# A change to a kernel

A Trainium2 kernel in Tile. Each change is traced through the code before it is run; then its result is given, and at the end why.

## The inputs

From the reference program:

~~~python
D_MODEL = 1024
BATCH = 1
SEQ = 256
DEPTH = 4
N_MIXERS = 4
N_HEADS = 8
HEAD_DIM = D_MODEL // N_HEADS
D_FF = 4 * D_MODEL
ROPE_THETA = 10000.0
NORM_EPS = 1e-6
NEG_INF = -1e30
NSA_KV_GROUPS = 2
NSA_HEADS_PER_GROUP = N_HEADS // NSA_KV_GROUPS
NSA_CMP_BLOCK = 32
NSA_CMP_STRIDE = 16
NSA_SEL_BLOCK = 64
NSA_SEL_TOPK = 16
NSA_WINDOW = 512
NSA_QBLOCK = 64
NSA_FORCE_BONUS = 1000.0
NSA_IN_DIM = N_HEADS * HEAD_DIM + 6 * NSA_KV_GROUPS * HEAD_DIM + 3 * N_HEADS
SB_QBLOCK = 128
CONV_WIDTH = 31
MOBA_BLOCK = 256
MOBA_TOPK = 3
MOBA_QBLOCK = 32
N_NSA = (DEPTH + 3) // 4
N_SB = (DEPTH + 2) // 4
N_CONV = (DEPTH + 1) // 4
N_MOBA = DEPTH // 4
kernel_name = 'hybrid_nsa_stickbreak_conformer_moba_trunk'
_drawn_inputs = setup_inputs
def setup_inputs(seed: int = 0) -> dict:
    key = jax.random.key(seed)
    keys = iter(jax.random.split(key, 32))
    def w(shape, fan_in):
        return jax.random.normal(next(keys), shape, jnp.float32) * (fan_in ** -0.5)
    def gain(shape):
        return 1.0 + 0.05 * jax.random.normal(next(keys), shape, jnp.float32)
    def small(shape, s):
        return s * jax.random.normal(next(keys), shape, jnp.float32)
    D, DH, L = D_MODEL, HEAD_DIM, NSA_CMP_BLOCK
    return {
        'x': jax.random.normal(next(keys), (BATCH, SEQ, D), jnp.float32),
        'attn_norm': gain((DEPTH, D)),
        'mlp_norm': gain((DEPTH, D)),
        'mlp_w_up': w((DEPTH, D, D_FF), D),
        'mlp_w_down': w((DEPTH, D_FF, D), D_FF),
        'nsa_w_in': w((N_NSA, D, NSA_IN_DIM), D),
        'nsa_q_norm': gain((N_NSA, DH)),
        'nsa_k_norm': gain((N_NSA, 3, DH)),
        'nsa_cmp_pos': small((N_NSA, 2, L, DH), 0.1),
        'nsa_w_cmp': w((N_NSA, 2, L, DH, DH), L * DH),
        'nsa_w_out': w((N_NSA, N_HEADS * DH, D), N_HEADS * DH),
        'sb_w_in': w((N_SB, D, 3 * N_HEADS * DH), D),
        'sb_w_out': w((N_SB, N_HEADS * DH, D), N_HEADS * DH),
        'conv_w_in': w((N_CONV, D, 2 * D), D),
        'conv_dw_w': w((N_CONV, CONV_WIDTH, D), CONV_WIDTH),
        'conv_dw_b': small((N_CONV, D), 0.02),
        'conv_ln_g': gain((N_CONV, D)),
        'conv_ln_b': small((N_CONV, D), 0.02),
        'conv_w_out': w((N_CONV, D, D), D),
        'moba_w_in': w((N_MOBA, D, 3 * N_HEADS * DH), D),
        'moba_q_norm': gain((N_MOBA, DH)),
        'moba_k_norm': gain((N_MOBA, DH)),
        'moba_w_out': w((N_MOBA, N_HEADS * DH, D), N_HEADS * DH),
    }
def setup_inputs(seed=0):
    import zlib
    import numpy as np
    out = dict(_drawn_inputs(seed))
    spreads = {}
    factors = {'nsa_q_norm': 3.948,
     'nsa_k_norm': 4.259,
     'conv_dw_b': 4.145,
     'conv_ln_g': 3.298,
     'conv_ln_b': 8.0,
     'moba_q_norm': 8.0,
     'moba_k_norm': 8.0}
    for name, (base, spread) in spreads.items():
        noise = np.random.default_rng([zlib.crc32(name.encode()), seed]).standard_normal(out[name].shape)
        drawn = base * np.exp(spread * noise) if base else spread * noise
        out[name] = __import__('jax').numpy.asarray(drawn.astype(out[name].dtype))
    for name, factor in factors.items():
        out[name] = (out[name] * factor).astype(out[name].dtype)
    return out
~~~

## The kernel

This version passes the check below. Parts that the changes do not touch are left out, as marked.

~~~python
import math
from contextlib import ExitStack
import numpy as np
import concourse.bass as bass
import concourse.tile as tile
from concourse import mybir
from concourse._compat import with_exitstack
F32 = mybir.dt.float32
F32R = mybir.dt.float32r
AF = mybir.ActivationFunctionType
ALU = mybir.AluOpType
AX = mybir.AxisListType
P = 128
S = 256
D = 1024
NT = S // P
KT = D // P
DFF = 4096
NH = 8
DH = 128
EPS = 1e-6
SCALE = DH ** -0.5
NEG = -1e30
CW = 31
NEG_SUM = -1e20
CU = 288
SUMS = ((0, 1, 2, 3), (4, 5), (6, 7))
CONV_PLAN = (
# ... lines 29 to 37 left out
EARLY = 1
LATE = 8
STEPS = ((0, 1), (1, 1), (2, 2), (4, 2), (6, 2))
TURNS = (6,)
UNITS = ((4, 0), (4, 1)) + tuple((h, t) for t in range(2) for h in range(5, 8))
M1 = 3
LAG = 1
UPF = 2
FIRST = 4
NSA_CHUNKS = (
# ... lines 48 to 54 left out
NSA_BASE = {"q": 0, "kc": 1024, "vc": 1280, "ks": 1536, "vs": 1792, "kw": 2048, "vw": 2304, "gates": 2560}
# ... lines 56 to 58 left out
def trunk(ctx: ExitStack, tc: tile.TileContext, A: dict, out: bass.AP):
    nc = tc.nc
    const = ctx.enter_context(tc.tile_pool(name="const", bufs=1))
    rawp = ctx.enter_context(tc.tile_pool(name="rawp", bufs=3))
    hlp = ctx.enter_context(tc.tile_pool(name="hlp", bufs=8))
    act = ctx.enter_context(tc.tile_pool(name="act", bufs=2))
    sm = ctx.enter_context(tc.tile_pool(name="sm", bufs=4))
    ps = ctx.enter_context(tc.tile_pool(name="ps", bufs=2, space=bass.MemoryType.PSUM))
    def bank(tag, name):
        return ps.tile([P, 512], F32, tag=tag, bufs=4 if tag == "B" else 2, name=name)
    def start_norm(i):
        n = Norm()
        n.g = gains[:, i]
        n.xT = act.tile([P, KT, 2, NT, P], F32R, tag="aT", name="xT")
        n.s2 = act.tile([P, S], F32, tag="s2", name="s2")
        return n
    def split(hi, lo, src):
        a = nc.scalar.copy(hi, src)
        return a, nc.vector.tensor_sub(lo, src, hi.bitcast(F32))
    def prep(n, m):
        gain_split(n, m)
        squares(n, m)
    def gain_split(n, m):
        hi = n.xT[:, m, 0].rearrange("p t c -> p (t c)")
        lo = n.xT[:, m, 1].rearrange("p t c -> p (t c)")
        nc.scalar.mul(hi, xr[:, m], n.g[:, m:m + 1])
        nc.vector.scalar_tensor_tensor(lo, xr[:, m], n.g[:, m:m + 1], hi.bitcast(F32), op0=ALU.mult, op1=ALU.subtract)
    def squares(n, m):
        if m == 0:
            nc.scalar.activation(n.s2, xr[:, m], AF.Square)
        else:
            sq = act.tile([P, S], F32, tag="sq", name="sq")
            nc.scalar.activation(sq, xr[:, m], AF.Square)
            nc.vector.tensor_add(n.s2, n.s2, sq)
    def token_stats(n, tag):
        o = bank(tag, "ms")
        for t in range(NT):
            nc.tensor.matmul(o[:, 2 * t:2 * t + 2], lhsT=n.s2[:, t * P:(t + 1) * P], rhs=mean[:, 0:2], start=t == 0,
                             stop=t == NT - 1, skip_group_check=True)
        n.me = sm.tile([P, NT], F32, tag="nme", name="nme")
        nc.vector.tensor_scalar(n.me, o[:, 0:2 * NT].rearrange("p (t c) -> p t c", c=2)[:, :, 0], EPS, None,
                                op0=ALU.add)
    def finish(m, o, n):
        nc.vector.tensor_add(xr[:, m], xr[:, m], o)
        prep(n, m)
    def rstd(n):
        r = sm.tile([P, NT], F32, tag="rstd", name="rstd")
        nc.gpsimd.tensor_tensor(r, n.me, nhalf[:, :NT], op=ALU.pow)
        return [r[:, t:t + 1] for t in range(NT)]
    def broadcast_rows(dst, cols, tag):
        o = bank(tag, "bc")
        for t in range(NT):
            nc.tensor.matmul(o[:, t * P:(t + 1) * P], lhsT=cols[t].to_broadcast([P, P]), rhs=ident, start=t == 0,
                             stop=t == NT - 1, skip_group_check=True)
        if dst is None:
            return o
        nc.scalar.copy(dst, o[:, :S])
    def piece(src, n, parts, before=None):
        raw = rawp.tile([P, 2048], F32, tag="raw", name="raw")
        w = n // parts
        if before is None:
            nc.sync.dma_start(raw[:, :n], src)
        got = []
        for i in range(parts):
            wh = hlp.tile([P, 1024], F32R, tag="wh", name="wh")
            wl = hlp.tile([P, 1024], F32R, tag="wl", name="wl")
            r = raw[:, i * w:(i + 1) * w]
            if before is not None:
                before()
                nc.sync.dma_start(r, src[:, i * w:(i + 1) * w])
            nc.scalar.copy(wh[:, :w], r)
            nc.vector.tensor_sub(wl[:, :w], r, wh[:, :w].bitcast(F32))
            got.append((wh, wl))
        return got
    def col_chunk(w, off, width, before=None, halves=(0, 1)):
        views = []
        for half in halves:
            n = 4 * width
            for wh, wl in piece(w[:, off + half * n:off + (half + 1) * n], n, 2, before):
                for k in range(2):
                    views.append((wh[:, k * width:(k + 1) * width], wl[:, k * width:(k + 1) * width]))
        return views
    waiting = []
    def flush():
        while waiting:
            waiting.pop(0)()
    def mm3(o, aT, kt, t, w, first, last):
        wh, wl = w
        nc.tensor.matmul(o, lhsT=aT[:, kt, 0, t, :], rhs=wh, start=first, stop=False)
        nc.tensor.matmul(o, lhsT=aT[:, kt, 0, t, :], rhs=wl, start=False, stop=False)
        nc.tensor.matmul(o, lhsT=aT[:, kt, 1, t, :], rhs=wh, start=False, stop=last)
    def proj(aT, views, width, tags):
        os_ = [bank(tag, "proj") for tag in tags]
        for kt in range(KT):
            if kt in TURNS and waiting:
                waiting.pop(0)()
            for t in range(NT):
                mm3(os_[t][:, :width], aT, kt, t, views[kt], kt == 0, kt == KT - 1)
        return os_
    def proj_T(aT, v, fs):
        os_ = [bank("B", "projT") for f in fs]
        for kt in range(KT):
            for o, f in zip(os_, fs):
                c = slice(f * P, (f + 1) * P)
                nc.tensor.matmul(o, lhsT=v[kt][0][:, c], rhs=aT[:, kt], start=kt == 0, stop=False)
                nc.tensor.matmul(o[:, :S], lhsT=v[kt][1][:, c], rhs=aT[:, kt, 0], start=False, stop=kt == KT - 1)
        return os_
    def mm3_T(o, w, aT, kt, first, last):
        wh, wl = w
        nc.tensor.matmul(o, lhsT=wh, rhs=aT[:, kt, 0], start=first, stop=False, skip_group_check=True)
        nc.tensor.matmul(o, lhsT=wh, rhs=aT[:, kt, 1], start=False, stop=False, skip_group_check=True)
        nc.tensor.matmul(o, lhsT=wl, rhs=aT[:, kt, 0], start=False, stop=last, skip_group_check=True)
    class Acc:
        def __init__(self):
            self.b = {}
        def add(self, m, w, aT, kt, first, last):
            if m // 2 not in self.b:
                self.b[m // 2] = bank("AC"[m // 4], f"acc{m // 2}")
            fs = slice(m * P, (m + 1) * P)
            mm3_T(self.tile(m), (w[0][:, fs], w[1][:, fs]), aT, kt, first and m % 2 == 0, last)
        def tile(self, m):
            return self.b[m // 2][:, (m % 2) * S:(m % 2 + 1) * S]
    class Out:
        def __init__(self, aT, w, n, early=4):
            self.aT, self.n = aT, n
            self.w, self.src = [], w
            self.acc = Acc()
            if early:
                self.load(range(early))
        def load(self, parts):
            for i in parts:
                self.w += piece(self.src[:, i * 2048:(i + 1) * 2048], 2048, 2)
        def go(self, kts, ms):
            last = KT - 1 in kts
            pairs = [(m, kt) for m in ms for kt in kts] if last else [(m, kt) for kt in kts for m in ms]
            for m, kt in pairs:
                self.acc.add(m, self.w[kt], self.aT, kt, kt == 0, kt == KT - 1)
                if kt == KT - 1:
                    finish(m, self.acc.tile(m), self.n)
    def mlp(i, n, nxt_i, side=None):
        with tc.tile_pool(name=f"mlp{i}", bufs=2) as mp:
# ... lines 200 to 204 left out
            rinv = sm.tile([P, NT], F32, tag="rinv", name="rinv")
            if final:
                xs = [mp.tile([P, D], F32, tag=f"xs{t}", bufs=1, name=f"xs{t}") for t in range(NT)]
            def stats():
                token_stats(n, "B")
                nc.vector.reciprocal(rinv, n.me)
                if final:
                    for t in range(NT):
                        for c in range(2):
                            pt = bank("B", "xt")
                            for k in range(4):
                                nc.tensor.transpose(pt[:, k * P:(k + 1) * P], xr[:, 4 * c + k, t * P:(t + 1) * P],
                                                    ident)
                            nc.scalar.copy(xs[t][:, c * 512:(c + 1) * 512], pt)
            def add(t, h):
                y = mp.tile([P, 512], F32, tag="y", name="y")
                moved = nc.scalar.mul(y, rows[t, h], rinv[:, t:t + 1])
                def go():
                    pt = bank("A", "yT")
                    for k in range(4):
                        nc.tensor.transpose(pt[:, k * P:(k + 1) * P], y[:, k * P:(k + 1) * P], ident)
                    x = xr[:, 4 * h:4 * h + 4, t * P:(t + 1) * P]
                    nc.vector.tensor_add(x, x, pt.rearrange("p (a b) -> p a b", b=P))
                    if t == NT - 1:
                        for k in range(4):
                            gain_split(nxt, 4 * h + k)
                waiting.append(go)
                return moved
            def up(j):
                v = col_chunk(A[f"up{i}"], j * 4096, 512)
                s = mp.tile([P, 4, S], F32, tag="s", name="s")
                os_ = []
                for f in range(4):
# ... lines 238 to 240 left out
                    b = mp.tile([P, S], F32, tag="b", name="b")
                    nc.scalar.copy(b, o[:, S:])
                    nc.vector.tensor_add(s[:, f], o[:, :S], b)
                q = mp.tile([P, 4, S], F32, tag="q", name="q")
                nc.vector.scalar_tensor_tensor(q, s, 0.0, s, op0=ALU.max, op1=ALU.mult)
                u = mp.tile([P, 4, 2, NT, P], F32R, tag="u", name="u")
# ... lines 247 to 249 left out
            def down(j):
# ... lines 251 to 254 left out
                for h in range(2):
                    sl = slice(h * 512, (h + 1) * 512)
                    for t in range(NT):
                        if j == 0:
                            rows[t, h] = bank("AC"[h], f"dn{t}{h}")
                        for k in range(4):
                            mm3(rows[t, h], u, k, t, (w[k][0][:, sl], w[k][1][:, sl]), j == 0 and k == 0,
# ... lines 262 to 264 left out
                        if final:
                            nc.vector.scalar_tensor_tensor(xs[t][:, sl], rows[t, h], rinv[:, t:t + 1], xs[t][:, sl],
                                                           op0=ALU.mult, op1=ALU.add)
                            nc.sync.dma_start(out[t * P:(t + 1) * P, sl], xs[t][:, sl])
                        else:
                            moved = add(t, h)
# ... lines 271 to 287 left out
    def gain_tables(eng, G, tabs, gains, gsw, n):
        st = rawp.tile([P, 2048], F32, tag="raw", name="tabs")
        g = st[:, :2 * n * DH].rearrange("p (i n d) -> p i n d", i=2, n=n)
        for i, a in enumerate((gains, gsw)):
            nc.sync.dma_start(g[:, i], bass.AP(tensor=a.tensor, offset=a.offset, ap=[[0, P], [DH, n], [1, DH]]))
        cs = st[:, 1024:].rearrange("p (t q i d) -> p t q i d", t=NT, q=2, i=2)
        nc.sync.dma_start(cs, tabs)
        for t in range(NT):
            for i in range(2):
                eng.tensor_tensor(G[:, t, i, 0], g[:, i, 0], cs[:, t, 0, i], op=ALU.mult)
                eng.tensor_tensor(G[:, t, i, 1:], g[:, i, 1:],
                                        cs[:, t, 1, i][:, None, :].to_broadcast([P, n - 1, DH]), op=ALU.mult)
    def swapped(a, nh):
        return bass.AP(tensor=a.tensor, offset=a.offset + 64, ap=[a.ap[0], [DH, nh], [-64, 2], [1, 64]])
    def head_scale(pool, v, nh, me, dst):
        sq = pool.tile([P, 4, DH], F32, tag="t2", bufs=3, name="sq")
        nc.scalar.activation(sq[:, :nh], v, AF.Square)
        ss = sm.tile([P, 4], F32, tag="ss", name="ss")
        nc.vector.tensor_reduce(ss[:, :nh], sq[:, :nh], axis=AX.X, op=ALU.add)
        nc.vector.tensor_scalar(ss[:, :nh], ss[:, :nh], me, None, op0=ALU.add)
        nc.gpsimd.tensor_tensor(dst, ss[:, :nh], nhalf[:, :nh], op=ALU.pow)
    def rope(pool, src, nh, g1, g2, shape4=None):
        m1 = pool.tile([P, 4, DH], F32, tag="m1", bufs=M1, name="m1")
        m2 = pool.tile([P, 4, DH], F32, tag="t2", bufs=3, name="m2")
        v = src.rearrange("p (h d) -> p h d", d=DH)
        if shape4 is None:
            nc.vector.tensor_tensor(m1[:, :nh], v, g1, op=ALU.mult)
            nc.vector.tensor_tensor(m2[:, :nh].rearrange("p h (a b) -> p h a b", b=64), swapped(src, nh),
                                    g2.rearrange("p h (a b) -> p h a b", b=64), op=ALU.mult)
        else:
            for i in range(2):
                h2 = slice(2 * i, 2 * i + 2)
                nc.vector.tensor_tensor(m1[:, h2], v[:, h2], g1[i], op=ALU.mult)
                nc.vector.tensor_tensor(m2[:, h2].rearrange("p h (a b) -> p h a b", b=64),
                                        swapped(src[:, 2 * i * DH:], 2),
                                        g2[i].rearrange("p h (a b) -> p h a b", b=64), op=ALU.mult)
        nc.vector.tensor_add(m1[:, :nh], m1[:, :nh], m2[:, :nh])
        return m1
    def normed(pool, src, nh, me):
        rs = sm.tile([P, 4], F32, tag="rs4", name="rs4")
        v = src.rearrange("p (h d) -> p h d", d=DH)
        head_scale(pool, v, nh, me, rs[:, :nh])
        qn = pool.tile([P, 4 * DH], F32, tag="t2", bufs=3, name="qn")
        nc.vector.tensor_tensor(qn[:, :nh * DH].rearrange("p (h d) -> p h d", d=DH), v,
                                rs[:, :nh, None].to_broadcast([P, nh, DH]), op=ALU.mult)
        return qn[:, :nh * DH]
    def head_eps(n):
        got = []
        for t in range(NT):
            e = sm.tile([P, 1], F32, tag="heps", name="heps")
            nc.vector.tensor_scalar(e, n.me[:, t:t + 1], DH * EPS, None, op0=ALU.mult)
            got.append(e)
        return got
    def nsa(n, first):
        aT = n.xT
        nxt = start_norm(4)
        with tc.tile_pool(name="nsa", bufs=1) as sp:
            G = sp.tile([P, NT, 2, 4, DH], F32, name="G")
            mks = sp.tile([P, 256], F32, name="mks")
            mk = sp.tile([P, 256], F32R, name="mk")
            diag2 = mk[:, None, :P].to_broadcast([P, 2, P])
            posT = sp.tile([P, 2, 32], F32, name="posT")
            qT = sp.tile([P, NH, S], F32, name="qT")
            kcat = sp.tile([P, 2, 544], F32, name="kcat")
            vv = sp.tile([P, NT, 2, 2, DH], F32, name="vv")
            gates = sp.tile([P, NT, NH, 3], F32, name="gates")
            rq = sp.tile([P, NT, NH], F32, name="rq")
            nrq = sp.tile([P, NT, NH], F32, name="nrq")
            vcmp = sp.tile([32, DH], F32, name="vcmp")
            nc.vector.memset(kcat[:, :, 256:288], 0.0)
            nc.vector.memset(vcmp, 0.0)
            oT = act.tile([P, KT, 2, NT, P], F32R, tag="aT", name="oT")
            with tc.tile_pool(name="nsw", bufs=2) as wp:
                he, rx, nrx = [], [], []
                def stats():
                    token_stats(n, "B")
                    he.extend(head_eps(n))
                    rx.extend(rstd(n))
                    for t in range(NT):
                        r_ = sm.tile([P, 1], F32, tag="nrx", name="nrx")
                        nc.vector.tensor_scalar(r_, rx[t], -1.0, None, op0=ALU.mult)
                        nrx.append(r_)
                def transpose_to(dsts, srcs):
                    def go():
                        pt = bank("B", "pt")
                        for i, s_ in enumerate(srcs):
                            nc.tensor.transpose(pt[:, i * P:(i + 1) * P], s_, ident)
                        for d_, (a, b) in dsts:
                            nc.scalar.copy(d_, pt[:, a * P:b * P].rearrange("p (a b) -> p a b", b=P))
                    waiting.append(go)
                def queries(t, src, h0, nh):
                    v = src.rearrange("p (h d) -> p h d", d=DH)
                    head_scale(wp, v, nh, he[t], rq[:, t, h0:h0 + nh])
                    nc.vector.tensor_scalar(nrq[:, t, h0:h0 + nh], rq[:, t, h0:h0 + nh], -1.0, None, op0=ALU.mult)
                    r = rope(wp, src, nh, G[:, t, 0, 0:1].to_broadcast([P, nh, DH]),
                             G[:, t, 1, 0:1].to_broadcast([P, nh, DH]))
                    transpose_to([(qT[:, h0:h0 + nh, t * P:(t + 1) * P], (0, nh))], [r[:, h] for h in range(nh)])
                kcT = wp.tile([P, 2, 2, S], F32, tag="kcT", bufs=1, name="kcT")
# ... lines 386 to 389 left out
                def chunk(ci):
# ... lines 391 to 400 left out
                    for t in range(NT):
# ... lines 402 to 405 left out
                        if ci == 0:
# ... lines 407 to 409 left out
                            vc = wp.tile([P, 2, DH], F32, tag="vc", name="vc")
# ... lines 411 to 413 left out
                        elif ci == 1:
                            kn = normed(wp, o, 4, he[t])
                            g1, g2 = ([G[:, t, i, 2 + k:3 + k].to_broadcast([P, 2, DH]) for k in range(2)]
                                      for i in range(2))
                            r = rope(wp, kn, 4, g1, g2, True)
                            base = 288 * t
                            transpose_to([(kcat[:, :, base:base + P], (0, 2)),
                                          (kcat[:, :, base + P:base + 2 * P], (2, 4))], [r[:, h] for h in range(4)])
                        elif ci == 2:
                            queries(t, o, 0, 4)
                        elif ci == 5:
                            queries(t, o[:, :384], 5, 3)
                        else:
                            g = ci - 3
                            nc.scalar.mul(vv[:, t, :, g], o[:, :256].rearrange("p (a b) -> p a b", b=P), rx[t])
                            if ci == 3:
                                gt = wp.tile([P, 24], F32, tag="gt", name="gt")
                                nc.scalar.activation(gt, o[:, 256:280], AF.Exp, scale=nrx[t])
                                nc.vector.tensor_scalar(gt, gt, 1.0, None, op0=ALU.add)
                                nc.vector.reciprocal(gates[:, t].rearrange("p a b -> p (a b)"), gt)
                            else:
                                queries(t, o[:, 256:384], 4, 1)
                def tables():
                    nc.sync.dma_start(mks, A["nsa_mask"])
                    nc.vector.tensor_copy(mk, mks)
                    nc.gpsimd.tensor_copy(identr, ident)
                    nc.sync.dma_start(posT, A["nsa_pos"])
                def compress():
                    for kv in range(2):
                        win = wp.tile([P, 960], F32, tag="win", bufs=1, name="win").rearrange(
                            "p (l g n) -> p l g n", g=2, n=15)
                        kc = kcT[:, kv]
                        for g in range(2):
                            src = bass.AP(tensor=kc.tensor, offset=kc.offset + g * S,
                                          ap=[kc.ap[0], [1, 32], [16, 15]])
                            nc.vector.tensor_tensor(win[:, :, g], src,
                                                    posT[:, kv, :, None].to_broadcast([P, 32, 15]), op=ALU.add)
                        pc = bank("B", "pc")
                        for hf in range(2):
                            raw = rawp.tile([P, 2048], F32, tag="raw", name="rawc")
                            nc.sync.dma_start(raw, A["nsa_cmp"][:, kv, hf * 2048:(hf + 1) * 2048])
                            for l in range(16):
                                ll = hf * 16 + l
                                nc.tensor.matmul(pc[:30, :DH], lhsT=win[:, ll].rearrange("p a b -> p (a b)"),
                                                 rhs=raw[:, l * DH:(l + 1) * DH], start=ll == 0, stop=ll == 31)
                        if kv == 0:
                            flush()
                            kk = wp.tile([32, DH], F32, tag="kk", bufs=1, name="kk")
                            nc.scalar.copy(kk[:30], pc[:30, :DH])
                            pt = bank("B", "pt")
                            nc.tensor.transpose(pt[:, :30], kk[:30], ident[:30, :30])
                            for g in range(2):
                                nc.scalar.copy(kcat[:, g, 256:286], pt[:, :30])
                        else:
                            nc.scalar.copy(vcmp[:30], pc[:30, :DH])
                def scores(h, t):
                    g = h // 4
                    w = (1 + t) * P
                    q = qT[:, h, t * P:(t + 1) * P]
                    r_, nr = rq[:, t, h:h + 1], nrq[:, t, h:h + 1]
                    mx = sm.tile([P, 3], F32, tag="mx", name="mx")
                    if t == 0:
                        s0 = bank("B", "sc")
                        nc.tensor.matmul(s0[:, 256:288], lhsT=identr, rhs=mk[:, P + 32 * g:][:, :32],
                                         start=True, stop=False, skip_group_check=True)
                        nc.tensor.matmul(s0[:, :256], lhsT=identr, rhs=diag2, start=False, stop=False,
                                         skip_group_check=True)
                        nc.tensor.matmul(s0[:, :288], lhsT=q, rhs=kcat[:, g, :288], start=False, stop=True,
                                         skip_group_check=True)
                        nc.vector.tensor_reduce(mx[:, 0:2], s0[:, :256].rearrange("p (a b) -> p a b", b=P),
                                                axis=AX.X, op=ALU.max)
                        views = [s0[:, :P], s0[:, P:256], s0[:, 256:288]]
                    else:
                        kb = kcat[:, g]
                        views = []
                        for br in range(2):
                            s0 = bank("B", f"sc{br}")
                            nc.tensor.matmul(s0[:, P:256], lhsT=identr, rhs=mk[:, :P], start=True, stop=False,
                                             skip_group_check=True)
                            if br == 0:
                                nc.tensor.matmul(s0[:, 256:288], lhsT=identr, rhs=mk[:, P + 64 + 32 * g:][:, :32],
                                                 start=False, stop=False, skip_group_check=True)
                                nc.tensor.matmul(s0[:, 256:288], lhsT=q, rhs=kb[:, 256:288], start=False, stop=False,
                                                 skip_group_check=True)
                                cmp_view = s0[:, 256:288]
                            rhs = bass.AP(tensor=kb.tensor, offset=kb.offset + br * P,
                                          ap=[kb.ap[0], [288, 2], [1, P]])
                            nc.tensor.matmul(s0[:, :256], lhsT=q, rhs=rhs, start=False, stop=True,
                                             skip_group_check=True)
                            nc.vector.tensor_reduce(mx[:, br:br + 1], s0[:, :256], axis=AX.X, op=ALU.max)
                            views.append(s0[:, :256])
                        views.append(cmp_view)
                    nc.vector.tensor_reduce(mx[:, 2:3], views[2], axis=AX.X, op=ALU.max)
                    nm = sm.tile([P, 3], F32, tag="nm", name="nm")
                    nc.vector.tensor_scalar(nm, mx, NEG_SUM, nr, op0=ALU.max, op1=ALU.mult)
                    pr = wp.tile([P, 544], F32, tag="pr", bufs=4, name="pr")
                    sums = sm.tile([P, 3], F32, tag="sums", name="sums")
                    for br, (a, b) in enumerate(((0, w), (w, 2 * w), (2 * w, 2 * w + 32))):
                        nc.scalar.activation(pr[:, a:b], views[br], AF.Exp, bias=nm[:, br:br + 1], scale=r_,
                                             accum_out=sums[:, br:br + 1])
                    co = sm.tile([P, 3], F32, tag="co", name="co")
                    nc.vector.tensor_scalar(co, sums, 1e-30, None, op0=ALU.max)
                    nc.vector.reciprocal(co, co)
                    nc.vector.tensor_mul(co, co, gates[:, t, h])
                    v = pr[:, :2 * w].rearrange("p (a b) -> p a b", a=2)
                    nc.vector.tensor_tensor(v, v, co[:, 0:2, None].to_broadcast([P, 2, w]), op=ALU.mult)
                    nc.vector.tensor_scalar(pr[:, 2 * w:2 * w + 32], pr[:, 2 * w:2 * w + 32], co[:, 2:3], None,
                                            op0=ALU.mult)
                    return pr
                def mix(h, t, pr):
                    g = h // 4
                    nb = 1 + t
                    w = nb * P
                    pp = bank("C", "pp")
                    for i in range(2 * nb):
                        nc.tensor.transpose(pp[:, i * P:(i + 1) * P], pr[:, i * P:(i + 1) * P], ident)
                    PT = wp.tile([P, 4, P], F32, tag="PT", bufs=3, name="PT")
                    nc.scalar.copy(PT[:, :2 * nb], pp[:, :2 * w].rearrange("p (a b) -> p a b", b=P))
                    po = bank("C", "po")
                    nc.tensor.transpose(po[:32, :P], pr[:, 2 * w:2 * w + 32], ident)
                    PTc = wp.tile([32, P], F32, tag="PTc", bufs=3, name="PTc")
                    nc.scalar.copy(PTc, po[:32, :P])
                    ov = po[:, P:256]
                    for k in range(2 * nb):
                        nc.tensor.matmul(ov, lhsT=vv[:, k % nb, k // nb, g], rhs=PT[:, k], start=k == 0, stop=False)
                    nc.tensor.matmul(ov, lhsT=vcmp, rhs=PTc, start=False, stop=True)
                    split(oT[:, h, 0, t], oT[:, h, 1, t], ov)
                def attend(units, first=None):
                    held = []
                    for i, (h, t) in enumerate(units):
                        if first and i in first:
                            first[i]()
                        held.append((h, t, scores(h, t)))
                        if i >= LAG:
                            mix(*held.pop(0))
                    for u in held:
                        mix(*u)
# ... lines 551 to 566 left out
    def stick(n):
        aT = n.xT
        nxt = start_norm(5)
        with tc.tile_pool(name="sb", bufs=1) as sp, tc.tile_pool(name="sbw", bufs=2) as wp:
            mkr = sp.tile([P, 384], F32R, name="mkr")
            tri = sp.tile([P, 2, P], F32, name="tri")
            st = wp.tile([P, 384], F32, tag="e", bufs=3, name="st")
            nc.sync.dma_start(st, A["sb_mask"])
            nc.vector.tensor_copy(mkr, st)
            nc.sync.dma_start(tri, A["sb_tri"])
            qT = sp.tile([P, NH, S], F32, name="qT")
            kT = sp.tile([P, NH, S], F32, name="kT")
            vv = sp.tile([P, NT, D], F32, name="vv")
            rbc = sp.tile([P, S], F32, name="rbc")
            rx = []
            def stats():
                token_stats(n, "C")
                rx.extend(rstd(n))
                broadcast_rows(rbc, rx, "C")
            oT = act.tile([P, KT, 2, NT, P], F32R, tag="aT", name="oT")
            def heads_T(col, dst, h0, scale):
# ... lines 588 to 590 left out
                for f in range(4):
# ... lines 592 to 596 left out
                    b = wp.tile([P, S], F32, tag="b", name="b")
                    nc.scalar.copy(b, o[:, S:])
                    nc.vector.tensor_add(b, o[:, :S], b)
                    nc.vector.scalar_tensor_tensor(dst[:, h0 + f], b, scale, rbc, op0=ALU.mult, op1=ALU.mult)
            def values(col, hf):
                v = col_chunk(A["sb_w"], col * 4096, 512)
                os_ = proj(aT, v, 512, "AC")
                for t in range(NT):
                    nc.scalar.mul(vv[:, t, hf * 512:(hf + 1) * 512], os_[t], rx[t])
            def weights(h):
                z = bank("B", "z")[:, :384]
                nc.tensor.matmul(z, lhsT=identr, rhs=mkr, start=True, stop=False, skip_group_check=True)
                nc.tensor.matmul(z[:, :S], lhsT=kT[:, h, :P], rhs=qT[:, h], start=False, stop=False,
                                 skip_group_check=True)
                nc.tensor.matmul(z[:, S:], lhsT=kT[:, h, P:], rhs=qT[:, h, P:], start=False, stop=True,
                                 skip_group_check=True)
                e = wp.tile([P, 384], F32, tag="e", bufs=3, name="e")
                nc.scalar.activation(e, z, AF.Abs)
                nc.scalar.activation(e, e, AF.Exp, scale=-1.0)
                nc.scalar.activation(e, e, AF.Ln, bias=1.0)
                s_ = wp.tile([P, 384], F32, tag="sp", bufs=3, name="sp_")
                nc.vector.scalar_tensor_tensor(s_, z, 0.0, e, op0=ALU.max, op1=ALU.add)
                nc.tensor.matmul(z[:, :S], lhsT=tri[:, 0], rhs=s_[:, :S], start=False, stop=False,
                                 skip_group_check=True)
                nc.tensor.matmul(z[:, P:S], lhsT=tri[:, 1], rhs=s_[:, S:], start=False, stop=False,
                                 skip_group_check=True)
                nc.tensor.matmul(z[:, S:], lhsT=tri[:, 0], rhs=s_[:, S:], start=False, stop=True,
                                 skip_group_check=True)
                a = wp.tile([P, 384], F32, tag="a", bufs=4, name="a")
                nc.scalar.activation(a, z, AF.Exp)
                return a
            def mix(h, a):
                ov = bank("B", "ov")
                hs = slice(h * DH, (h + 1) * DH)
                nc.tensor.matmul(ov[:, :S], lhsT=vv[:, 0, hs], rhs=a[:, :S], start=True, stop=False)
                nc.tensor.matmul(ov[:, P:S], lhsT=vv[:, 1, hs], rhs=a[:, S:], start=False, stop=True)
                split(oT[:, h, 0], oT[:, h, 1], ov[:, :S].rearrange("p (t c) -> p t c", c=P))
# ... lines 634 to 649 left out
    def taps_tile(ch):
        w = tapp.tile([P, 4, 2, P], F32, tag=f"taps{ch}", name=f"taps{ch}")
        nc.vector.tensor_tensor(w.rearrange("p g m (c q) -> p (g m c) q", q=32),
                                eye[:, None, :].to_broadcast([P, 32, 32]),
                                tp[:, ch, :, None].to_broadcast([P, 32, 32]), op=ALU.mult)
        taps[ch] = w
    def conv(n):
        aT = n.xT
        nxt = start_norm(6)
        with tc.tile_pool(name="cv", bufs=1) as sp, tc.tile_pool(name="cvw", bufs=2) as wp, \
                tc.tile_pool(name="cvd", bufs=2, space=bass.MemoryType.DRAM) as dp:
            cw = sp.tile([P, KT, 3], F32, name="cw")
            nc.sync.dma_start(cw, A["conv_small"])
            up = sp.tile([P, KT, CU], F32, name="upad")
            nc.vector.memset(up[:, :, :CW - 1], 0.0)
            nc.vector.memset(up[:, :, CW - 1 + S:], 0.0)
            ac = sp.tile([P, KT, S], F32, name="ac")
            rbc = sp.tile([P, S], F32, name="rbc")
            oT = act.tile([P, KT, 2, NT, P], F32R, tag="aT", name="oT")
            ust = {}
            def stack(ch):
                dr = dp.tile([P, CU], F32, tag="dr", name="dr")
                nc.sync.dma_start(dr, up[:, ch])
                n = 4 * CU - 4
                st = wp.tile([P, 4 * CU], F32, tag="st", name="st")
                nc.sync.dma_start(st[:, :n], bass.AP(tensor=dr.tensor, offset=dr.offset,
                                                     ap=[[1, 4], [4 * CU, 32], [1, n]]))
                ust[ch] = st
            def on_pe(ch):
                st = ust.pop(ch)
                for g in range(4):
                    o = bank("B", "cv")
                    for m in range(2):
                        nc.tensor.matmul(o[:, :S + 12], lhsT=taps[ch][:, g, m], rhs=st[:, g * CU + 16 * m:g * CU + 16 * m + S + 12],
# ... lines 684 to 691 left out
            su = sm.tile([P, NT, groups], F32, tag="su", name="su")
            s2 = sm.tile([P, NT, groups], F32, tag="su2", name="su2")
            nc_ = sm.tile([P, NT], F32, tag="ncm", name="ncm")
            def sums(i):
                chs = SUMS[i]
                w = len(chs) * P
                pts = [bank("AC"[t], "uT") for t in range(NT)]
                for k, ch in enumerate(chs):
                    for t in range(NT):
                        nc.tensor.transpose(pts[t][:, k * P:(k + 1) * P], ac[:, ch, t * P:(t + 1) * P], ident)
                def total(t):
                    nc.vector.tensor_reduce(su[:, t, i:i + 1], pts[t][:, :w], axis=AX.X, op=ALU.add)
                def square(t):
                    jk = wp.tile([P, 512], F32, tag="jk", name="jk")
                    nc.scalar.activation(jk[:, :w], pts[t][:, :w], AF.Square, bias=nc_[:, t:t + 1],
                                         accum_out=s2[:, t, i:i + 1])
# ... lines 708 to 716 left out
            def start_out(_):
                outs.append(Out(oT, A["conv_wo"], nxt, EARLY))
            def run(work):
                for kind, what in work:
                    {"stack": stack, "pe": on_pe, "sums": sums, "out": start_out}[kind](what)
            def gate(ch, o):
                ab = wp.tile([P, 2, S], F32, tag="ab", name="ab")
                nc.vector.tensor_tensor(ab, o.rearrange("p (a b) -> p a b", a=2),
                                        rbc[:, None, :].to_broadcast([P, 2, S]), op=ALU.mult)
                nc.scalar.activation(ab[:, 1], ab[:, 1], AF.Sigmoid)
                nc.vector.tensor_mul(up[:, ch, CW - 1:CW - 1 + S], ab[:, 0], ab[:, 1])
                run(CONV_PLAN[ch])
            ahead = [col_chunk(A["conv_w"], 0, 512)]
            for c in range(4):
                v = ahead.pop(0)
                if c < 3:
                    ahead.append(col_chunk(A["conv_w"], (c + 1) * 4096, 512))
                os_ = [bank("B", "ab") for f in range(2)]
                def products(f, kts):
                    for i in range(2):
                        fs = slice((2 * i + f) * P, (2 * i + f + 1) * P)
                        for kt in kts:
                            for m, (wi, xi) in enumerate(((0, 0), (0, 1), (1, 0))):
                                nc.tensor.matmul(os_[f][:, i * S:(i + 1) * S], lhsT=v[kt][wi][:, fs],
                                                 rhs=aT[:, kt, xi], start=kt == 0 and m == 0 and i == 0,
                                                 stop=kt == KT - 1 and m == 2, skip_group_check=True)
                if c == 0:
                    for kts in (range(4), range(4, 8)):
# ... lines 745 to 756 left out
            mr = sm.tile([P, 2, NT], F32, tag="mr", name="mr")
            pre = sm.tile([P, 3, NT], F32, tag="lnp", name="lnp")
            ve = sm.tile([P, NT], F32, tag="ve", name="ve")
            d_ = sm.tile([P, NT], F32, tag="dm", name="dm")
# ... lines 761 to 787 left out
    def moba(n):
        aT = n.xT
        nxt = start_norm(7)
        with tc.tile_pool(name="mb", bufs=1) as sp:
            G = sp.tile([P, NT, 2, 2, DH], F32, name="G")
            qT = sp.tile([P, NH, S], F32, name="qT")
            kT = sp.tile([P, NH, S], F32, name="kT")
            vv = sp.tile([P, NT, D], F32, name="vv")
            mkr = sp.tile([P, P], F32R, name="mkr")
            rq = sp.tile([P, NT, NH], F32, name="rq")
            oT = act.tile([P, KT, 2, NT, P], F32R, tag="aT", name="oT")
            with tc.tile_pool(name="mbw", bufs=2) as wp:
                st = wp.tile([P, 384], F32, tag="p2", bufs=4, name="st")
                he, rx = [], []
                def stats():
                    token_stats(n, "B")
                    he.extend(head_eps(n))
                    rx.extend(rstd(n))
                def heads(col, dst, h0, ty):
                    v = col_chunk(A["moba_w"], col * 4096, 512)
                    if col == 0:
                        gain_tables(nc.vector, G, A["rope"], A["moba_gain"], A["moba_gsw"], 2)
                        nc.sync.dma_start(st[:, :P], A["causal"])
                        nc.vector.tensor_copy(mkr, st[:, :P])
                    os_ = proj(aT, v, 512, "AC")
                    for t in range(NT):
# ... lines 814 to 816 left out
                        if ty == 1:
                            src = normed(wp, o, 4, he[t])
                        else:
                            src = o
                            head_scale(wp, o.rearrange("p (h d) -> p h d", d=DH), 4, he[t], rq[:, t, h0:h0 + 4])
                        r = rope(wp, src, 4, G[:, t, 0, ty:ty + 1].to_broadcast([P, 4, DH]),
                                 G[:, t, 1, ty:ty + 1].to_broadcast([P, 4, DH]))
                        def go(r=r, t=t):
                            pt = bank("B", "pt")
                            for h in range(4):
                                nc.tensor.transpose(pt[:, h * P:(h + 1) * P], r[:, h], ident)
                            nc.scalar.copy(dst[:, h0:h0 + 4, t * P:(t + 1) * P], pt.rearrange("p (a b) -> p a b", b=P))
                        waiting.append(go)
                def values(col, hf):
                    v = col_chunk(A["moba_w"], col * 4096, 512)
                    os_ = proj(aT, v, 512, "AC")
                    for t in range(NT):
                        nc.scalar.mul(vv[:, t, hf * 512:(hf + 1) * 512], os_[t], rx[t])
                def weights(h):
                    sc = bank("B", "sc")
                    nc.tensor.matmul(sc[:, P:384], lhsT=identr, rhs=mkr[:, None, :].to_broadcast([P, 2, P]), start=True,
                                     stop=False, skip_group_check=True)
                    nc.tensor.matmul(sc[:, :S], lhsT=qT[:, h, P:], rhs=kT[:, h], start=False, stop=False,
                                     skip_group_check=True)
                    nc.tensor.matmul(sc[:, S:384], lhsT=qT[:, h, :P], rhs=kT[:, h, :P], start=False, stop=True,
                                     skip_group_check=True)
                    nm = sm.tile([P, 2], F32, tag="nm", name="nm")
                    parts = ((1, slice(0, S)), (0, slice(S, 384)))
# ... lines 845 to 847 left out
                    p = wp.tile([P, 384], F32, tag="p2", bufs=4, name="p")
                    sums = sm.tile([P, 2], F32, tag="sums", name="sums")
# ... lines 850 to 853 left out
                    for t, sl in parts:
                        nc.vector.tensor_scalar(p[:, sl], p[:, sl], sums[:, t:t + 1], None, op0=ALU.mult)
                    pp = bank("B", "pp")
                    for i, c in enumerate((S, 0, P)):
                        nc.tensor.transpose(pp[:, i * P:(i + 1) * P], p[:, c:c + P], ident)
                    pT = wp.tile([P, 384], F32, tag="pT", bufs=4, name="pT")
                    nc.scalar.copy(pT, pp[:, :384])
                    return pT
                def mix(h, pT):
                    ov = bank("B", "ov")
                    hs = slice(h * DH, (h + 1) * DH)
                    nc.tensor.matmul(ov[:, :S], lhsT=vv[:, 0, hs], rhs=pT[:, :S], start=True, stop=False)
                    nc.tensor.matmul(ov[:, P:S], lhsT=vv[:, 1, hs], rhs=pT[:, S:], start=False, stop=True)
                    split(oT[:, h, 0], oT[:, h, 1], ov[:, :S].rearrange("p (t c) -> p t c", c=P))
# ... lines 868 to 878 left out
                values(5, 1)
                o = Out(oT, A["moba_wo"], nxt)
                o.go(range(4), range(8))
                for h in range(4):
                    mix(4 + h, pT[h])
                o.go(range(4, 8), range(8))
        return nxt
    xr = const.tile([P, KT, S], F32, name="xr")
    gains = const.tile([P, 8, KT], F32, name="gains")
    ident = const.tile([P, P], F32, name="ident")
    nc.scalar.dma_start(gains, A["norms"])
    nc.scalar.dma_start(ident, A["ident"])
    nhalf = const.tile([P, 4], F32, name="nhalf")
    nc.vector.memset(nhalf, -0.5)
    mean = const.tile([P, P], F32, name="mean")
    nc.vector.memset(mean, 1.0 / D)
    n = start_norm(0)
    feats = list(range(0, KT, 2))
    def load_x():
        m = feats.pop(0)
        nc.sync.dma_start(xr[:, m:m + 2], A["x"][:, m:m + 2])
        for i in range(2):
            prep(n, m + i)
    identr = const.tile([P, P], F32R, name="identr")
    n = nsa(n, load_x)
    n = mlp(0, n, 1)
    n = stick(n)
    taps = {}
    with tc.tile_pool(name="taps", bufs=1) as tapp:
        tp = tapp.tile([P, KT, 32], F32, name="tp")
        nc.sync.dma_start(tp, A["conv_taps"])
        eye = tapp.tile([P, 32], F32, name="eye")
        nc.sync.dma_start(eye, A["eye32"])
        n = mlp(1, n, 2, taps_tile)
        n = conv(n)
    n = mlp(2, n, 3)
    n = moba(n)
    mlp(3, n, None)
def _chunks(w, cols):
    out = []
    for c in cols:
        a = np.concatenate([w[:, i:j] for i, j in c], axis=1)
        out.append(a.reshape(KT, P, -1).transpose(1, 0, 2).reshape(P, -1))
    return np.ascontiguousarray(np.concatenate(out, axis=1))
def _even(n, width=512):
    return [[(i, i + width)] for i in range(0, n, width)]
def _constants():
    half = DH // 2
    inv = (np.float32(10000.0) ** (-np.arange(half, dtype=np.float32) / np.float32(half))).astype(np.float32)
    ang = (np.arange(S, dtype=np.float32)[:, None] * inv[None, :]).astype(np.float32).astype(np.float64)
    c, s = np.cos(ang), np.sin(ang)
    r = math.sqrt(DH)
    tab = np.stack([np.concatenate([c, c], 1) * r, np.concatenate([-s, s], 1) * r], 1)
    tab = np.stack([tab * SCALE, tab], 1)
    rope = np.ascontiguousarray(tab.reshape(NT, P, 2, 2, DH).transpose(1, 0, 2, 3, 4)).astype(np.float32)
    i = np.arange(P)
    diag = np.where(i[None, :] <= i[:, None], 0.0, NEG)
# ... lines 936 to 948 left out
    return {
        "ident": np.eye(P, dtype=np.float32), "rope": rope, "causal": causal,
        "nsa_mask": np.ascontiguousarray(mask.astype(np.float32)), "sb_mask": sbm, "sb_tri": np.ascontiguousarray(tri),
    }
def _layout(x):
# ... lines 954 to 988 left out
    a["eye32"] = np.tile(np.eye(32, dtype=np.float32), (4, 1))
# ... lines 990 to 993 left out
def kernel(**inputs):
# ... lines 995 to 998 left out
    aps = {k[3:]: nc.dram_tensor(k, v.shape, mybir.dt.from_np(v.dtype), kind="ExternalInput").ap()
           for k, v in arrays.items()}
    out = nc.dram_tensor("out", (S, D), F32, kind="ExternalOutput").ap()
# ... lines 1002 to 1008 left out
~~~

## The check

Each version is built for the chip and then run in the instruction-level simulator with its race detector on. The run must end, and the outputs must be finite and agree with the reference within bounds. A version can fail by a data race, a semaphore race, a deadlock, NaN or inf, wrong values, a read of memory that it has not written, or a refusal by the build. The simulator fills memory that was never written with NaN and refuses most reads of bytes that still belong to an earlier tile. Tile gives a tile its slot at its first write; tiles of one tag take their slots in the order in which the code first writes them, while other ready work may be reordered; a deadlock over slots is found when the kernel is built.

## Change 1, to the kernel above

~~~diff
--- before.py
+++ after.py
@@ -354,8 +354,6 @@
             rq = sp.tile([P, NT, NH], F32, name="rq")
             nrq = sp.tile([P, NT, NH], F32, name="nrq")
             vcmp = sp.tile([32, DH], F32, name="vcmp")
-            nc.vector.memset(kcat[:, :, 256:288], 0.0)
-            nc.vector.memset(vcmp, 0.0)
             oT = act.tile([P, KT, 2, NT, P], F32R, tag="aT", name="oT")
             with tc.tile_pool(name="nsw", bufs=2) as wp:
                 he, rx, nrx = [], [], []
@@ -438,15 +436,16 @@
                     nc.vector.tensor_copy(mk, mks)
                     nc.gpsimd.tensor_copy(identr, ident)
                     nc.sync.dma_start(posT, A["nsa_pos"])
+                    nc.sync.dma_start(eye, A["eye32"])
                 def compress():
                     for kv in range(2):
-                        win = wp.tile([P, 960], F32, tag="win", bufs=1, name="win").rearrange(
-                            "p (l g n) -> p l g n", g=2, n=15)
+                        win = wp.tile([P, 32, 32], F32, tag="win", bufs=1, name="win")
+                        nc.vector.memset(win[:, :, 30:], 0.0)
                         kc = kcT[:, kv]
                         for g in range(2):
                             src = bass.AP(tensor=kc.tensor, offset=kc.offset + g * S,
                                           ap=[kc.ap[0], [1, 32], [16, 15]])
-                            nc.vector.tensor_tensor(win[:, :, g], src,
+                            nc.vector.tensor_tensor(win[:, :, 15 * g:15 * g + 15], src,
                                                     posT[:, kv, :, None].to_broadcast([P, 32, 15]), op=ALU.add)
                         pc = bank("B", "pc")
                         for hf in range(2):
@@ -454,18 +453,22 @@
                             nc.sync.dma_start(raw, A["nsa_cmp"][:, kv, hf * 2048:(hf + 1) * 2048])
                             for l in range(16):
                                 ll = hf * 16 + l
-                                nc.tensor.matmul(pc[:30, :DH], lhsT=win[:, ll].rearrange("p a b -> p (a b)"),
-                                                 rhs=raw[:, l * DH:(l + 1) * DH], start=ll == 0, stop=ll == 31)
+                                j = 32 * (l % 4)
+                                nc.tensor.matmul(pc[j:j + 32, :DH], lhsT=win[:, ll],
+                                                 rhs=raw[:, l * DH:(l + 1) * DH], start=ll < 4, stop=ll >= 28,
+                                                 skip_group_check=True)
                         if kv == 0:
                             flush()
-                            kk = wp.tile([32, DH], F32, tag="kk", bufs=1, name="kk")
-                            nc.scalar.copy(kk[:30], pc[:30, :DH])
-                            pt = bank("B", "pt")
-                            nc.tensor.transpose(pt[:, :30], kk[:30], ident[:30, :30])
+                        part = wp.tile([P, DH], F32, tag="part", name="part")
+                        nc.scalar.copy(part, pc[:, :DH])
+                        pt = bank("B", "pt")
+                        if kv == 0:
+                            nc.tensor.matmul(pt[:, :32], lhsT=part, rhs=eye, start=True, stop=True)
                             for g in range(2):
-                                nc.scalar.copy(kcat[:, g, 256:286], pt[:, :30])
+                                nc.scalar.copy(kcat[:, g, 256:288], pt[:, :32])
                         else:
-                            nc.scalar.copy(vcmp[:30], pc[:30, :DH])
+                            nc.tensor.matmul(pt[:32, :DH], lhsT=eye, rhs=part, start=True, stop=True)
+                            nc.scalar.copy(vcmp, pt[:32, :DH])
                 def scores(h, t):
                     g = h // 4
                     w = (1 + t) * P
@@ -900,6 +903,7 @@
         for i in range(2):
             prep(n, m + i)
     identr = const.tile([P, P], F32R, name="identr")
+    eye = const.tile([P, 32], F32, name="eye")
     n = nsa(n, load_x)
     n = mlp(0, n, 1)
     n = stick(n)
@@ -907,8 +911,6 @@
     with tc.tile_pool(name="taps", bufs=1) as tapp:
         tp = tapp.tile([P, KT, 32], F32, name="tp")
         nc.sync.dma_start(tp, A["conv_taps"])
-        eye = tapp.tile([P, 32], F32, name="eye")
-        nc.sync.dma_start(eye, A["eye32"])
         n = mlp(1, n, 2, taps_tile)
         n = conv(n)
     n = mlp(2, n, 3)
~~~

### Trace

1. The hunks, in order.
- Hunk 1 removes the VectorE memsets of `kcat[:, :, 256:288]` and `vcmp` (pool `nsa`).
- Hunk 2a adds the `eye` load (SP queue) to `tables()`.
- Hunk 2b reshapes `win` (tag `win`, bufs=1) from [P, 960] to [P, 32, 32], adds a memset of columns 30:32 and writes group g to columns 15g:15g+15.
- Hunk 3a sends the 32 matmuls to `pc[j:j + 32, :DH]` (tag B) with new start/stop flags.
- Hunk 3b adds `part` (tag `part`, pool `nsw`, 2 slots), a `pt` bank for both kv, two fold matmuls with `eye`, and wider copies into `kcat` and `vcmp`.
- Hunks 4 and 5 move `eye` [P, 32] from pool `taps` to pool `const` and drop its later load.

2. Is all of `win` written before it is read? The memset covers columns 30, 31 of all 32 rows l. g=0 writes 0:15 and g=1 writes 15:30. The output shape [P, 32, 15] matches `src` (`[1, 32], [16, 15]`) and the broadcast of `posT`. The largest source offset is 31 + 16·14 = 255, inside S = 256. The old column index was g·15 + n, and it is unchanged. The memset sits inside the kv loop, so the second `win` tile gets its own zeros. `win[:, ll]` is a contiguous [128, 32] fp32 operand, fully written.

3. The single `win` slot: kv=1's first write is the memset, which waits for kv=0's 32 matmuls. Those need `win`, `raw` and `pc`, none of which depends on a later VectorE instruction. The memset and the adds touch disjoint columns. No cycle forms here.

4. The matmul loop by hand, with j = 32·(l % 4); since 16 is a multiple of 4, l % 4 = ll % 4.
- ll=0: partitions 0:32, start. ll=1: 32:64, start. ll=2: 64:96, start. ll=3: 96:128, start.
- ll=4: 0:32, no start. ll=16 (hf=1, l=0): 0:32, neither flag.
- ll=28..31: j = 0, 32, 64, 96, each with stop.
Each quadrant collects eight products, and each has one start and one stop.

5. Does the start at ll=1 clear the bits of the group begun at ll=0? The Trainium skill, "PSUM — Partial Sum Buffer", states that a first matmul clears the written-bits over the bank only on the 32-partition quadrants it writes, and that groups in different quadrants of one bank are independent. Each output is exactly one quadrant, so ll=4 finds the bits of ll=0 set on columns 0:128 and adds. The page's warning concerns two open groups in the same quadrant, and here each quadrant holds one.

6. Is the output at partition 96 legal, and do the four tiles collide in one bank? The Trainium skill, "TensorE: Matmul & The Clock Gate", gives tile positions 0/32/64/96, with the column taken from the output's start partition, and reports a 4×4 packing. It also carries a remark from the ISA's bus table that quadrant 3 is not supported, which concerns the bus selection field. Against that remark stands the measured 16-tile packing, which uses four column groups. All four tiles have K = 128 from partition 0, so they share one row tile. The PSUM page allows different column tiles in one bank at once. `skip_group_check=True` is set for the interleaved groups. Whether the builder accepts base 96 for an fp32 matmul cannot be read from the printed lines; no printed line breaks a stated rule.

7. `nc.scalar.copy(part, pc[:, :DH])` reads 128 partitions × 128 columns. Step 4 shows all four quadrants written over `:DH`, each with M = 32. Rows 30, 31 of each quadrant are zero times finite weights, so 0. The read follows all 32 writes as a tracked dependency on the same tile.

8. The fold for kv=0: `lhsT=part` [128, 128], `rhs=eye` [128, 32] gives out[d, c] = Σ_p part[p, d]·eye[p, c]. `a["eye32"] = np.tile(np.eye(32), (4, 1))` makes eye[p, c] = 1 where p % 32 = c. So out[d, c] sums part[c], part[32+c], part[64+c], part[96+c] at column d: the full sum over 32 values of l, transposed. The shape [128, 32] equals `pt[:, :32]`. Columns 30, 31 are zero, the values the removed memset left in `kcat[:, g, 286:288]`.

9. The fold for kv=1: `lhsT=eye` (M = 32), `rhs=part` (N = 128) gives out[c, d], the same sum untransposed, in `pt[:32, :DH]`. The copy fills all 32 rows of `vcmp`, with rows 30, 31 zero. Both operands are fp32 in SBUF from partition 0, and the output is fp32 in PSUM. Only the order of summation differs from before.

10. The removed memsets. `kcat[:, g, 256:288]` is now first written by the copy in `compress`, for both g, across all 32 columns. The other columns come from `transpose_to` with base 0 (0:256) and base 288 (288:544). `scores` reads 256:288 and `mix` reads `vcmp`. The calls of `compress` and `attend` are in lines 551 to 566, left out. The passing version already needed columns 256:286 from `compress` before those reads, since a read earlier would have seen zeros and missed the compressed branch; the two extra columns ride in the same copy. The memsets carried their own write-before-write waits. Later first writes merely give `kcat` and `vcmp` their single slots later.

11. Who writes `eye` before its first read? The name is bound in `trunk` before `nsa(n, load_x)` runs, so `tables()` and `compress()` resolve it. The order of `tables()` and `compress()` is left out. `compress` reads `posT`, whose only writer is the DMA in `tables()`, so `tables()` is traced first, and the `eye` load on the next line precedes the fold. `taps_tile` reads the same tile later; `const` stays open for the whole kernel and nothing else writes it.

12. Tag B has 4 slots. For kv=0: `pc`, then `flush()` issues waiting transposes, each taking a `pt` released after its ScalarE copies, then the new `pt`. `pc` is released after the `part` copy, which needs only the matmuls. kv=1 adds one bank: `pc`, copy to `part`, `pt`, copy to `vcmp`, a straight chain. `part` has two tiles for two slots. Banks held across `compress` by the caller are left out, but `pc` is free before `pt` is needed, so the peak does not rise.

13. Space per partition: `win` 3840 → 4096 B (+256), `part` 2 × 512 = 1024 B replaces `kk` 512 B (+512), `eye` +128 B. Growth is 896 B during `nsa` and 128 B in phases outside `taps`. The total cannot be formed from the printed lines.

14. No fault follows from the printed lines. The riskiest new access is the write to `pc[j:j + 32, :DH]` with four interleaved groups, including base 96; `start=ll < 4` with `skip_group_check=True` closes the accumulation question. A build refusal over that tile position or over space is possible but not shown. The removed zeros are restored by `nc.vector.memset(win[:, :, 30:], 0.0)`. The version is expected to pass.

Verdict before the run: it passes the check (chance of passing: 77 in 100).

### Result

The version passed the check. It also gave the right result on a Trainium2 chip.

## Why change 1 passed

A near version read memory that it had not written, or went out of bounds:

~~~text
RuntimeError: Attempt to read data for sbuf tensor win_649 (id: 124) accessed memory that's potentially conflicting with
  - win_583 (line 442, id: 120)
~~~

From that version to this one:

~~~diff
--- before.py
+++ after.py
@@ -441,6 +441,5 @@
                     for kv in range(2):
                         win = wp.tile([P, 32, 32], F32, tag="win", bufs=1, name="win")
-                        if kv == 0:
-                            nc.vector.memset(win[:, :, 30:], 0.0)
+                        nc.vector.memset(win[:, :, 30:], 0.0)
                         kc = kcT[:, kv]
                         for g in range(2):
~~~

The change removes the memsets of `kcat[:, :, 256:288]` and `vcmp` and widens `win` to 32 columns. The adds write only `15 * g:15 * g + 15`, which is columns 0:30, while each matmul reads all 32 through `lhsT=win[:, ll]`. Columns 30 and 31 have one writer, `nc.vector.memset(win[:, :, 30:], 0.0)`. It runs on both trips of `for kv in range(2)`, and each trip creates a new `win` tile in the single slot (`bufs=1`).

The near version put the memset under `if kv == 0:`. The second tile's columns 30:32 then still belonged to the first tile. The message names two tiles called `win`: a read of `win_649` conflicting with `win_583`. The reader is likely a kv=1 matmul; the message does not name it. The deciding rule is the check's, shown by the message: for most reads, a tile must write under its own name every byte read from it. On a chip the shared slot would likely still hold zeros there (not run).

The second risk is four groups in one bank. The Trainium skill, "PSUM — Partial Sum Buffer", states that a first matmul clears written-bits only on the quadrants it writes. `start=ll < 4` gives each quadrant one start before its other seven products. The chip run gave the right result with this layout.

The trace in hindsight. Step 2 decided it by noting that the memset sits inside the kv loop; steps 4 and 5 closed the accumulation.

Step 3's "none of which depends on a later VectorE instruction" also assumed that the `raw` and `pc` slots come free; their earlier holders are partly left out, and the passing build bears it out. 

Steps 10, 11 and 12 rested on the left-out calls of `tables`, `compress` and `attend`.

The result settles the doubts of steps 6 and 13: the build accepted the output at partition 96 and the 896 B of growth, and the chip run was right with both.

To carry over. When a tile created inside a loop has padding columns that only a memset writes and a matmul reads, check that the memset runs for every new tile. A `bufs=1` slot reused by the next tile does not pass on the earlier tile's zeros to most reads under the check.
